# A change to a kernel

A Trainium2 kernel in Tile. Each change is traced through the code before it is run; then its result is given, and at the end why.

## The inputs

From the reference program:

~~~python
D_MODEL = 2048
BATCH = 1
SEQ = 256
DEPTH = 2
N_EVEN = (DEPTH + 1) // 2
N_ODD = DEPTH // 2
D_FF = 256 * ((8 * D_MODEL + 3 * 256 - 1) // (3 * 256))
A_WIDTH = D_MODEL
A_CHUNK = 128
A_GROUP = 128
A_HEADS = A_WIDTH // A_GROUP
B_HEAD_DIM = 64
B_WIDTH = D_MODEL
B_HEADS = B_WIDTH // B_HEAD_DIM
B_GROUPS = 4
B_HPG = B_HEADS // B_GROUPS
B_STATE = 128
B_CONV = 4
B_CHUNK = 128
B_CONV_CH = B_WIDTH + 2 * B_GROUPS * B_STATE
AB_IN = 2 * A_WIDTH + B_WIDTH + B_CONV_CH + B_HEADS
AB_MIX = A_WIDTH + B_WIDTH
ATT_HEAD_DIM = 128
N_ATT_HEADS = D_MODEL // ATT_HEAD_DIM
D_HEADS = N_ATT_HEADS // 4
C_HEADS = N_ATT_HEADS - D_HEADS
C_WIDTH = C_HEADS * ATT_HEAD_DIM
D_WIDTH = D_HEADS * ATT_HEAD_DIM
CD_IN = 3 * (C_WIDTH + D_WIDTH)
CD_MIX = C_WIDTH + D_WIDTH
C_QBLOCK = 128
MOBA_BLOCK = 256
MOBA_TOPK = 3
MOBA_QSUB = 32
kernel_name = "hybrid_gmlp_ssd_stickbreak_moba_block"
~~~

The reference program's inputs, by name, type and shape:

~~~text
x: float32 [1, 256, 2048]
c: float32 [1, 2048]
norm_mix_g: float32 [2, 2048]
norm_ffn_g: float32 [2, 2048]
ada_w: float32 [2, 2048, 12288]
ada_b: float32 [2, 12288]
ffn_w_gate: float32 [2, 2048, 5632]
ffn_w_up: float32 [2, 2048, 5632]
ffn_w_down: float32 [2, 5632, 2048]
ab_w_in: float32 [1, 2048, 9248]
ab_w_out: float32 [1, 4096, 2048]
gm_ln_g: float32 [1, 2048]
gm_ln_b: float32 [1, 2048]
gm_w_s: float32 [1, 16, 128, 128]
gm_b_s: float32 [1, 16, 128]
ssd_conv_w: float32 [1, 4, 3072]
ssd_conv_b: float32 [1, 3072]
ssd_dt_bias: float32 [1, 32]
ssd_a_log: float32 [1, 32]
ssd_d: float32 [1, 32]
ssd_norm_g: float32 [1, 2048]
cd_w_in: float32 [1, 2048, 6144]
cd_w_out: float32 [1, 2048, 2048]
moba_q_norm_g: float32 [1, 128]
moba_k_norm_g: float32 [1, 128]
~~~

## The kernel

This version passes the check below. Parts that the changes do not touch are left out, as marked.

~~~python
from collections import deque
from contextlib import ExitStack
import concourse.bass as bass
import concourse.tile as tile
from concourse import mybir
from concourse._compat import with_exitstack
F32 = mybir.dt.float32
F32R = mybir.dt.float32r
AF = mybir.ActivationFunctionType
OP = mybir.AluOpType
AX = mybir.AxisListType
PSUM = bass.MemoryType.PSUM
P = 128
S = 256
D = 2048
KT = D // P
# ... lines 17 to 24 left out
GROUPS = ((0, 4), (4, 5), (9, 7))
FGROUPS = ((0, 8), (8, 8))
FPAIRS = 6
W_AHEAD = 4000
LAGS = (2, 4, 6)
W_BUFS = 4
A_BUFS = 3
FIRST_A = (7, 8, 9)
# ... lines 33 to 39 stand in the diff
ORDER = ("x4", "v0", "x5", "v1", "x0", "v2", "x1", "v3", "x2", "z0", "x3", "z1", "z2", "z3")
LN_AT = 9
GM_AT = (9, 11, 12, 13)
SSD_AT = (12, 14, 16, 18)
@with_exitstack
def trunk(ctx: ExitStack, tc: tile.TileContext, x, c, norm_mix_g, norm_ffn_g, ada_w, ada_b,
          ffn_w_gate, ffn_w_up, ffn_w_down, ab_w_in, ab_w_out, gm_ln_g, gm_ln_b, gm_w_s, gm_b_s,
# ... lines 47 to 49 left out
    V, A, G, T = nc.vector, nc.scalar, nc.gpsimd, nc.tensor
    cst = ctx.enter_context(tc.tile_pool(name="cst", bufs=1))
    res = ctx.enter_context(tc.tile_pool(name="res", bufs=1))
    hp = ctx.enter_context(tc.tile_pool(name="hp", bufs=1))
    dram = ctx.enter_context(tc.tile_pool(name="dram", bufs=1, space=bass.MemoryType.DRAM))
    stg = ctx.enter_context(tc.tile_pool(name="stg", bufs=3))
    adp = ctx.enter_context(tc.tile_pool(name="adp", bufs=3))
    blk = ctx.enter_context(tc.tile_pool(name="blk", bufs=14))
    tmp = ctx.enter_context(tc.tile_pool(name="tmp", bufs=6))
# ... lines 59 to 66 left out
    def t2(dt=F32):
        return tmp.tile([P, 512], dt, tag="t2", name="t2", bufs=6)
    def t1(dt=F32):
        return tmp.tile([P, S], dt, tag="t1", name="t1", bufs=6)
    def small(n, name):
        return tmp.tile([P, 8], F32, tag="sm", name=name, bufs=6)[:, 0:n]
    def pm():
        return psM.tile([P, 512], F32, tag="m", name="pm")
    ident = cst.tile([P, P], F32, name="ident")
    G.memset(ident, 0.0)
    G.affine_select(out=ident, in_=ident, compare_op=OP.not_equal, fill=1.0, base=0,
                    pattern=[[-1, P]], channel_multiplier=1)
    ones = cst.tile([P, P], F32, name="ones")
    G.memset(ones, 1.0)
    both_rows = t1()
    rows1, rows2 = both_rows[:, 0:P], both_rows[:, P:S]
    more_rows = t1()
    rows3, rows4 = more_rows[:, 0:P], more_rows[:, P:S]
    for r in (rows1, rows2, rows4):
        G.memset(r, 0.0)
    crow = t1()[:, 0:P]
# ... lines 88 to 98 stand in the diff
    eps6 = cst.tile([P, 1], F32, name="eps6")
    G.memset(eps6, 1e-6)
    eps5 = cst.tile([P, 1], F32, name="eps5")
    G.memset(eps5, 1e-5)
    identR = cst.tile([HB, HB], F32R, name="identR")
    V.tensor_copy(identR, ident[0:HB, 0:HB])
    def rowview(ap):
        return ap.rearrange("l (k p) -> (l k) p", p=P)
    def small_loads():
        for dst, src in ((rows2[0:96, :], ssd_conv_w[0].rearrange("j (k p) -> (j k) p", p=P)),
                         (rows2[96:120, :], ssd_conv_b[0].rearrange("(k p) -> k p", p=P)),
                         (rows4[0:96, :], ada_b[1].rearrange("(k p) -> k p", p=P)),
# ... lines 111 to 117 left out
            nc.sync.dma_start(dst, src)
            yield
    def to_cols(rows, name):
        ps = pm()
        T.transpose(ps[:, 0:P], rows, ident)
        t = cst.tile([P, P], F32, name=name)
# ... lines 124 to 130 stand in the diff
        T.matmul(o, ah, bl, start=False, stop=False, skip_group_check=True)
        T.matmul(o, al, bh, start=False, stop=last, skip_group_check=True)
    def mm(o, a, b, first=True, last=True):
        return T.matmul(o, a, b, start=first, stop=last, skip_group_check=True)
    ct, sel = {}, {}
    with tc.high_priority(offset=100000):
        silu_c = A.activation(crow[0:KT, :], crow[0:KT, :], AF.Silu)
        psc = pm()
        T.transpose(psc[:, 0:KT], crow[0:KT, :], ident[0:KT, 0:KT])
        ct[1] = cst.tile([P, KT], F32, name="ct1")
        V.tensor_copy(ct[1], psc[:, 0:KT])
    def more_cols():
        for nr, t in crows:
            n = KT * nr
            csil = t1()[0:n, 0:P].rearrange("g (r b) -> g r b", b=nr)
            for b in range(nr):
                last = A.activation(csil[:, :, b], t[0:n, 0:P // nr], AF.Silu)
            psc = pm()
            T.transpose(psc[:, 0:n], csil.rearrange("g r b -> g (r b)"), ident[0:n, 0:n])
            ct[nr] = cst.tile([P, n], F32, name="ct%d" % nr)
            V.tensor_copy(ct[nr], psc[:, 0:n])
            sel[nr] = cst.tile([P, nr], F32, name="sel%d" % nr)
# ... lines 153 to 155 left out
    adab = [None, None]
    mod = [[cst.tile([P, KT], F32, name="mod%d_%d" % (l, i)) for i in range(6)] for l in range(2)]
    have = set()
    def ada_unit(layer, base, stride, width, dst, nr=2):
        side = 2 if nr == 1 else 1
        wide = side * width
        nk = max(1, 1024 // wide)
        row = ada_w.shape[2]
        acc = adp.tile([P, 1024], F32, tag="acc", name="acc", bufs=2)[:, 0:wide]
# ... lines 165 to 172 left out
        def end():
# ... lines 174 to 187 left out
        for g0 in range(0, KT * nr, nk):
            raw = (bt() if nr == 1 and g0 not in FIRST_A else
                   adp.tile([P, 1024], F32, tag="araw", name="araw", bufs=A_BUFS))
# ... lines 191 to 202 left out
    first_mod = []
    gate_rows = {}
    def gate_to_rows(layer, sec):
        ps = pm()
# ... lines 207 to 212 left out
    def queue_sec(layer, sec, n=1):
        bg.append(ada_unit(layer, sec * D, 1024, 1024, [(sec + i // 2, 8 * (i % 2)) for i in range(2 * n)], 2 * n))
    def group_unit(layer, sh, k0, kg, nr=2):
        return ada_unit(layer, sh * D + k0 * P, D, kg * P, [(sh, k0), (sh + 1, k0)], nr)
    def modcol(layer, sec, kt):
        return mod[layer][sec][:, kt:kt + 1]
# ... lines 219 to 223 left out
    pace, npace = [], [0]
# ... lines 225 to 240 left out
    def pump():
# ... lines 242 to 250 left out
        while rate[1] >= 1.0:
            rate[1] -= 1.0
            if not step():
                rate[1] = 0.0
        take(lag[0])
    def need(layer, sec, kt):
        while (layer, sec, kt) not in have and (landed or bg):
            if landed:
# ... lines 259 to 278 stand in the diff
        i = 0
        while i < len(ks):
            n = 2 if i + 1 < len(ks) and ks[i + 1][0] == ks[i][0] + 1 else 1
            yield ks[i:i + n]
            i += n
    later = deque()
    dense_mm = [None]
    behind = [None]
    def run_later():
        while later:
# ... lines 289 to 293 left out
    def dense_ws(w, c0, ks, ahead=W_AHEAD):
        acc = psA.tile([P, 1024], F32, tag="acc", name="accps").rearrange("p (n t) -> p n t", n=4)
        done = 0
        for run in slabs(ks):
            run_prep()
            hi, lo = wslab(w, run[0][0], len(run), c0, 512, ahead)
            ops = []
            for i, (_, (bh, bl)) in enumerate(run):
                done += 1
                ops += [(hi[:, i, :], bh, done == 1, False), (hi[:, i, :], bl, False, False),
                        (lo[:, i, :], bh, False, done == len(ks))]
            if done <= 2:
                order = [(n, o) for i in (0, 2, 1) for n in range(4) for o in ops[i:i + 1]] \
                    + [(n, o) for n in range(4) for o in ops[3:]]
            else:
                order = [(n, o) for i in range(0, len(ops), 3) for n in range(4) for o in ops[i:i + 3]]
            for n, (a, b, first, final) in order:
                dense_mm[0] = T.matmul(acc[:, n, :], a[:, n * P:(n + 1) * P], b, start=first and n % 2 == 0,
                                       stop=final, skip_group_check=True)
            if done >= min(DEFER, len(ks)):
                run_later()
# ... lines 315 to 325 stand in the diff
            full = psA.tile([P, 1024], F32, tag="acc", name="accps").rearrange("p (n t) -> p n t", n=2)
# ... lines 327 to 333 stand in the diff
            begin = head and pi == 0
            made = []
            for j, run in enumerate(part):
                if not begin:
                    run_prep()
                made.append((run, *(ready.popleft() if ready else wslab(w, run[0][0], len(run), c0, 512, ahead))))
# ... lines 340 to 346 stand in the diff
                order = [(n, j, o) for j, o in enumerate(ops) for n in range(2)]
# ... lines 348 to 367 stand in the diff
        for j in range(2):
            ps = pm()
            for i in range(2):
                for cc in range(2):
                    n = 2 * j + i
                    transpose(ps[:, i * S + cc * P:i * S + (cc + 1) * P], src[:, cc, n * P:(n + 1) * P])
            use(j, ps.rearrange("p (n t) -> p n t", n=2))
    def hslot(k):
        return (hp.tile([P, S], F32R, tag="h%d" % k, name="h%d" % k),
                hp.tile([P, S], F32R, tag="l%d" % k, name="l%d" % k))
    def split(dst, src):
        A.activation(dst[0], src, AF.Copy)
        V.tensor_tensor(dst[1], src, dst[0].bitcast(F32), op=OP.subtract)
    xr = res.tile([P, 2, D], F32, name="xr")
    def rstd_of(sqs, scale):
        ps = pm()
# ... lines 384 to 389 left out
    class Ssq:
# ... lines 391 to 393 left out
        def add(self, t):
            if self.i == 0:
                A.activation(self.acc, t, AF.Square)
            else:
                sq = t1()
                A.activation(sq, t, AF.Square)
                V.tensor_tensor(self.acc, self.acc, sq, op=OP.add)
            self.i += 1
        def rstd(self):
            ps = pm()
            for cc in range(2):
                mm(ps[:, cc:cc + 1], self.acc[:, cc * P:(cc + 1) * P], ones[:, 0:1], first=(cc == 0))
            r = cst.tile([P, 2], F32, name="rby")
            A.activation(r, ps[:, 0:2], AF.Sqrt, bias=eps6, scale=1.0 / D)
            V.reciprocal(r, r)
            return r
# ... lines 410 to 425 stand in the diff
        return g
    xs = []
    fdst = []
    def grouped(blocks, groups, layer, sh, make, finish, rates, lags, heads=None, early=0):
        hs = []
        def begin(gi):
            k0, kg = groups[gi]
            if first_mod and gi == 0 and layer == 0 and sh == 0:
                return
            need(layer, sh, k0 + kg - 1)
            if not (early and gi):
                new_pace(QUIET if sh else 0)
            hs.extend(make(k0, kg))
        for gi, (k0, kg) in enumerate(groups):
            if not (early and gi):
                begin(gi)
            last = gi == len(groups) - 1
            rate[0], lag[0] = rates[gi], lags[gi]
            ks = [(k, hs[k]) for k in range(k0, k0 + kg)] if hs else []
            for i, (dense, w, c0, dst) in enumerate(blocks):
# ... lines 446 to 448 left out
                if not ks:
                    acc = opening(w, c0, kg)
                    hs.extend(hm)
                    ks = list(enumerate(hs))
                else:
                    acc = dense(w, c0, ks, ahead=300 if gi == 0 and sh == 0 else W_AHEAD, **args)
                if dst is None:
                    if gi == 0:
                        fdst.append(tb())
                    dst = fdst[i]
                with tc.high_priority(offset=600):
                    if gi == 0:
                        A.activation(dst, acc, AF.Copy)
                    else:
                        V.tensor_tensor(dst, acc, dst, op=OP.add)
                if last:
                    finish(i)
                if gi == 0 and sh == 0 and i == 10:
                    later_cols()
            if early:
                while preps:
                    run_prep()
        return hs
    with tc.high_priority(offset=50000):
        xtok = [xr[:, i // 2, (i % 2) * 1024:(i % 2 + 1) * 1024] for i in range(4)]
        for i in range(4):
            nc.sync.dma_start(xtok[i], x[0, (i // 2) * P:(i // 2 + 1) * P, (i % 2) * 1024:(i % 2 + 1) * 1024])
# ... lines 476 to 483 stand in the diff
        for i in range(8):
            junk = t2()
            with tc.issue_after(silu_c.ins):
                A.activation(junk, xtok[i // 2][:, 512 * (i % 2):512 * (i % 2 + 1)], AF.Square,
                             accum_out=half[:, i:i + 1])
        silus = more_cols()
        V.tensor_reduce(var0, half.rearrange("p (c i) -> p c i", c=2), axis=AX.X, op=OP.add)
        r0 = small(2, "rs")
        with tc.issue_after(silus.ins):
            A.activation(r0, var0, AF.Sqrt, bias=eps6, scale=1.0 / D)
        V.reciprocal(r0, r0)
        diag = t2()[:, 0:S]
        for cc in range(2):
            V.tensor_scalar(diag[:, cc * P:(cc + 1) * P], ident, r0[:, cc:cc + 1], None, op0=OP.mult)
        for k in range(0, KT, 2):
            ps = pm()
            for j in range(2):
                for cc in range(2):
                    src = xtok[2 * cc + (k + j) // 8][:, ((k + j) % 8) * P:((k + j) % 8 + 1) * P]
# ... lines 503 to 509 stand in the diff
        pre = cst.tile([P, GROUPS[0][1]], F32, name="pre")
        V.scalar_tensor_tensor(pre, adab[0][:, KT:KT + GROUPS[0][1]], 1.0, mixg[:, 0:GROUPS[0][1]],
                               op0=OP.add, op1=OP.mult)
        with tc.issue_after(last.ins):
            psw = pm()
            for t in firsts[10:]:
                mm(psw, ident, t)
        take()
    def opening(w, c0, n):
        new_pace()
        last = {}
        def run(eng, f):
            with (tc.issue_after(last[eng]) if eng in last else ExitStack()):
                i = f()
            last[eng] = i.ins
# ... lines 525 to 531 stand in the diff
                wlast[0] = nc.sync.dma_start(raw[k], w[k * P:(k + 1) * P, c0:c0 + 512])
        def high(k):
            hi[k] = stg.tile([P, 1024], F32R, tag="hi", name="hi", bufs=3)[:, 0:512]
            run("A", lambda: A.activation(hi[k], raw[k], AF.Copy))
# ... lines 536 to 558 stand in the diff
                for c in range(4):
                    run("T", lambda: mm(acc[:, c, :], a[:, c * P:(c + 1) * P], b, first=k == 0 and i == 0 and c % 2 == 0,
                                        last=k == n - 1 and i == 2))
        with tc.high_priority(offset=50000):
            for k in range(n):
# ... lines 564 to 587 stand in the diff
        for k in range(n):
            pump()
        hm.extend(h[k] for k in range(n))
        return acc
    cols = {}
    def later_cols():
        with tc.issue_after(dense_mm[0].ins):
            cols[1] = to_cols(rows1, "cols1")
            cols[2] = to_cols(rows2, "cols2")
            adab[1] = to_cols(rows4, "adab1")
    w_in0 = ab_w_in[0]
    ssd = ctx.enter_context(tc.tile_pool(name="ssd", bufs=1))
# ... lines 600 to 604 left out
    parts0 = {"x": [(dense_ws, w_in0, XBC0 + 512 * i, xb[i]) for i in range(6)],
              "v": [(dense_as, w_in0, D + 512 * b, vt[b]) for b in range(4)],
              "z": [(dense_ws, w_in0, Z0 + 512 * g, zb[g]) for g in range(4)]}
    blocks0 = [parts0[o[0]][int(o[1])] for o in ORDER]
    def xtile(t):
# ... lines 610 to 618 stand in the diff
    dtk = st([P, 2, 2, HB], "dtk")
    atk = st([P, 2, HB], "atk")
    dte = st([P, HB], "dte")
    ath = st([HB, S], "ath", F32R)
    atl = st([HB, S], "atl", F32R)
    dcol = st([P, KT], "dcol")
    hb = st([P, 3, HB], "hb")
    def ssd_dt():
        wdt = t2().rearrange("p (k n) -> p k n", k=KT)
        with tc.issue_after(wlast[0].ins):
            nc.sync.dma_start(wdt, w_in0[:, DT0:DT0 + HB].rearrange("(k p) n -> p k n", p=P))
        wdh = t2(F32R).rearrange("p (k n) -> p k n", k=KT)
        made = A.activation(wdh, wdt, AF.Copy)
        wdl = t2(F32R).rearrange("p (k n) -> p k n", k=KT)
        V.tensor_tensor(wdl, wdt, wdh.bitcast(F32), op=OP.subtract)
# ... lines 634 to 641 left out
        for cc in range(2):
# ... lines 643 to 649 left out
        A.activation(de, de, AF.Exp, scale=-1.0)
        V.tensor_scalar(ds, de, 2.0, None, op0=OP.add)
        V.reciprocal(ds, ds)
        V.tensor_tensor(ds, ds, de, op=OP.mult)
        V.tensor_tensor(dq, ds, ds, op=OP.mult)
# ... lines 655 to 658 left out
        V.tensor_tensor(dp, dp, ds, op=OP.mult)
# ... lines 660 to 670 left out
        for cc in range(2):
# ... lines 672 to 678 left out
    def conv(t):
        s = xtile(t)
        y = t1()
        A.activation(y, s, AF.Identity, bias=cols[2][:, 96 + t:97 + t], scale=cols[2][:, 72 + t:73 + t])
        for j in (2, 1, 0):
            d = 3 - j
            V.scalar_tensor_tensor(y[:, d:S], s[:, 0:S - d], cols[2][:, j * 24 + t:j * 24 + t + 1], y[:, d:S],
                                   op0=OP.mult, op1=OP.add)
        A.activation(s, y, AF.Silu)
    def ssd_group(g):
        bT, cT = xtile(16 + g), xtile(20 + g)
        ps = pm()
        for cc in range(2):
# ... lines 692 to 698 stand in the diff
        A.activation(btok, ps[:, S:S + P], AF.Copy)
        xc = []
        for cc in range(2):
            ps = pm()
            for j in range(4):
                T.transpose(ps[:, j * P:(j + 1) * P], xtile(4 * g + j)[:, cc * P:(cc + 1) * P], ident)
            psv = ps.rearrange("p (h e) -> p h e", h=8)
            t = tmp.tile([P, 512], F32, tag="xc", name="xc", bufs=3)
            V.tensor_tensor(t.rearrange("p (h e) -> p h e", h=8), psv,
                            dtk[:, 0, cc, 8 * g:8 * g + 8, None].to_broadcast([P, 8, 64]), op=OP.mult)
            xc.append(t)
# ... lines 710 to 713 left out
        ps = pm()
# ... lines 715 to 717 left out
        for j in range(4):
# ... lines 719 to 726 left out
            for i in range(2):
                for cc in range(2):
                    cs = slice(i * S + cc * P, i * S + (cc + 1) * P)
                    A.activation(m[:, cs], bc[:, cs], AF.Relu, bias=atk[:, cc, 2 * kt + i:2 * kt + i + 1],
                                 scale=-1.0)
# ... lines 732 to 746 left out
    sums = st([P, 2, 4], "sums")
# ... lines 748 to 752 left out
        V.tensor_reduce(nmu, sums, axis=AX.X, op=OP.add)
# ... lines 754 to 759 left out
        V.tensor_reduce(rv, sqs, axis=AX.X, op=OP.add)
        A.activation(rv, rv, AF.Sqrt, bias=eps5, scale=1.0 / D)
# ... lines 762 to 767 left out
        for cc in range(2):
# ... lines 769 to 776 left out
        ps = pm()
# ... lines 778 to 797 left out
        V.tensor_tensor(zb[g], xb[g], zb[g], op=OP.mult)
# ... lines 799 to 825 left out
    for l, sec, n in ((0, 5, 1), (1, 0, 2), (1, 2, 1), (1, 3, 2), (1, 5, 1)):
# ... lines 827 to 830 left out
    ksm = [(k, hm[k]) for k in range(KT)]
    rate[0] = RATE
    for b in range(4):
        acc = dense_ws(w_in0, 512 * b, ksm)
        finish0(14 + b)
        with tc.high_priority(offset=600):
            A.activation(acc, acc, AF.Gelu_apprx_tanh)
            for h in range(4):
                V.tensor_tensor(mix(b, h), acc[:, h, :].rearrange("p (c t) -> p c t", c=2), mix(b, h), op=OP.mult)
    w_out0 = ab_w_out[0]
    def gate_tile(layer, sec, b):
        need(layer, sec, KT - 1)
# ... lines 843 to 849 stand in the diff
            xc = xr[:, cc, c0:c0 + 512]
            if scale is None:
                V.tensor_tensor(y[:, cc, :], acc[cc], g, op=OP.mult)
            else:
# ... lines 854 to 860 stand in the diff
                add(1)
# ... lines 862 to 869 stand in the diff
        else:
            for cc in range(2):
                V.scalar_tensor_tensor(y[:, cc, :], acc[:, cc, :], scale[:, cc:cc + 1], g, op0=OP.mult, op1=OP.mult)
        xc = xr[:, :, c0:c0 + 512]
        V.tensor_tensor(xc, y, xc, op=OP.add)
        for cc in range(2):
            if store:
                nc.sync.dma_start(out[0, cc * P:(cc + 1) * P, c0:c0 + 512], xr[:, cc, c0:c0 + 512])
            if stats is not None:
                stats.add(cc, b)
    class Stats:
        def __init__(self, name):
            self.part = cst.tile([P, 2, 4], F32, name="part" + name)
            self.r = cst.tile([P, 2], F32, name="rstd" + name)
            self.eps = cst.tile([P, 2], F32, name="eps" + name)
        def add(self, cc, b):
            junk = t2()
            c = slice(cc, cc + 1)
            sq = A.activation(junk, xr[:, cc, 512 * b:512 * (b + 1)], AF.Square, accum_out=self.part[:, cc, b:b + 1])
            if b == 2:
                e = self.eps[:, c]
                V.tensor_reduce(e, self.part[:, cc, 0:3], axis=AX.X, op=OP.add)
                V.tensor_scalar(e, e, 1.0 / D, 1e-6, op0=OP.mult, op1=OP.add)
                if cc == 1:
                    with tc.issue_after(sq.ins):
                        A.activation(small(1, "warm"), eps6, AF.Sqrt)
            if b == 3:
                self.sqrt = A.activation(self.r[:, c], self.part[:, cc, 3:4], AF.Sqrt, bias=self.eps[:, c],
                                         scale=1.0 / D).ins
        def end(self, cc):
            c = slice(cc, cc + 1)
            V.reciprocal(self.r[:, c], self.r[:, c])
# ... lines 902 to 912 stand in the diff
            if c * 4 >= len(self.hs) or (c, cc) in self.xn:
                return None
            t = self.xn[(c, cc)] = t2()
            src, r = xr[:, cc, 512 * c:512 * (c + 1)], self.stats.r[:, cc:cc + 1]
            if c:
                return A.activation(t, src, AF.Copy, scale=r).ins
            for i in (0, S):
                if on_dve:
                    last = V.tensor_scalar(t[:, i:i + S], src[:, i:i + S], r, None, op0=OP.mult)
                else:
                    last = A.activation(t[:, i:i + S], src[:, i:i + S], AF.Copy, scale=r)
            return last.ins
        def high(self, k, ps, dst):
            return A.activation(self.hs[k][0][:, dst], ps, AF.Identity, bias=modcol(self.layer, self.sh, k),
                                scale=self.gs[k]).ins
        def value(self, k, ps, t):
            return V.tensor_scalar(t, ps, self.gs[k], modcol(self.layer, self.sh, k), op0=OP.mult, op1=OP.add).ins
        def low(self, k, t, dst):
            h, l = self.hs[k]
            return V.tensor_tensor(l[:, dst], t, h[:, dst].bitcast(F32), op=OP.subtract).ins
        def head(self, cc):
            dst = slice(cc * P, (cc + 1) * P)
            with tc.high_priority(offset=600):
                if cc == 0:
# ... lines 937 to 953 stand in the diff
                with tc.issue_after(act):
                    if cc == 0:
                        self.stats.add(1, 3)
                        act = self.stats.sqrt
                    else:
                        act = self.scale(1, 1)
                for k in range(4):
                    t = t1()[:, 0:P]
                    with tc.issue_after(dve):
                        self.value(k, ps[k], t)
                        dve = self.low(k, t, dst)
                        if (cc, k) == (0, 2):
                            self.stats.end(1)
                self.last = act, dve
                if cc:
                    pace[:] = [self.last] * 4
        def pair(self, j, paced):
            c = j // 2
            with tc.high_priority(offset=600), ExitStack() as behind:
                behind.enter_context(tc.issue_after(dense_mm[0].ins))
                if paced:
                    for i in self.last:
                        behind.enter_context(tc.issue_after(i))
                ps = pm()
                for i in range(2):
# ... lines 979 to 991 stand in the diff
                    pace.extend([self.last] * 2)
        def queue(self, j0, n, paced=True):
            for j in range(j0, j0 + n):
                preps.append(lambda j=j: self.pair(j, paced))
    ya = []
    for k in range(KT):
        h = hslot(k)
        split([t.rearrange("p (c t) -> p c t", c=2) for t in h], mix(k // 4, k % 4))
        ya.append(h)
    for b in range(4):
        g = gate_tile(0, 2, b)
        acc = dense_as(w_out0, 512 * b, [(k, ya[k]) for k in range(KT)])
        finish0(18 + b)
        with tc.high_priority(offset=600):
            residual(acc, g, b)
    rby = ssqy.rstd()
    yb = []
    for k in range(KT):
        z = zb[k // 4][:, k % 4, :]
        h = hslot(k)
        A.activation(h[0], z, AF.Copy, scale=cols[1][:, 64 + k:65 + k])
        V.scalar_tensor_tensor(h[1], z, cols[1][:, 64 + k:65 + k], h[0].bitcast(F32), op0=OP.mult, op1=OP.subtract)
        yb.append(h)
# ... lines 1015 to 1024 stand in the diff
        new_pace(QUIET)
        n = Norm(stats, layer, sh, gcols, g0)
        with tc.high_priority(offset=600):
            n.slots(0, KT)
        n.queue(2, 6)
        return n
    def ffn_split(sg, f, a):
# ... lines 1032 to 1034 left out
        later.append(lambda: flip(sg, use))
        for n in range(4):
            a.append((f + n, (ah[:, n, :], al[:, n, :])))
    def ffn_in(layer, hf, f0, nb, a, head=None):
        ks = [(k, hf[k]) for k in range(KT)]
        for b in range(nb):
            c0 = (f0 + 4 * b) * P
            acc = dense_as(ffn_w_gate[layer], c0, ks, head=head if b == 0 else None)
# ... lines 1043 to 1045 left out
            acc = dense_as(ffn_w_up[layer], c0, ks)
            with tc.high_priority(offset=600):
                V.tensor_tensor(sg, acc, sg, op=OP.mult)
                ffn_split(sg, f0 + 4 * b, a)
    def ffn_out(layer, a, stats=None, store=False, then=None):
# ... lines 1051 to 1060 stand in the diff
            hs = normf.slots(k0, kg)
        if k0:
            preps.append(lambda: [normf.scale(k0 // 4, cc) for cc in range(2)])
        normf.queue(k0 // 2 if k0 else 2, kg // 2 if k0 else kg // 2 - 2, not k0)
        return hs
    a = []
    fblocks = []
    for b in range(FPAIRS):
        fblocks.append((dense_as, ffn_w_gate[0], 512 * b, None))
        fblocks.append((dense_as, ffn_w_up[0], 512 * b, None))
    def finishf(i):
        t = fdst[i]
        with tc.high_priority(offset=600):
# ... lines 1074 to 1084 left out
    stats = Stats("m1")
    ffn_out(0, a, stats, then=(cd_w_in[0], VD0))
    w_in1, w_out1 = cd_w_in[0], cd_w_out[0]
# ... lines 1088 to 1101 left out
    def v_block(c0, head=None):
        acc = dense_as(w_in1, c0, ks1, head=head)
        t = bt().rearrange("p (c n) -> p c n", c=2)
        with tc.high_priority(offset=600):
# ... lines 1106 to 1109 left out
    for c0, gcol in ((QD0, 80), (KD0, 81)):
        acc = dense_ws(w_in1, c0, ks1)
        t = b4()
        with tc.high_priority(offset=600):
# ... lines 1114 to 1128 left out
        ps = pm()
# ... lines 1130 to 1143 left out
        ps = pm()
# ... lines 1145 to 1148 left out
        ps = pm()
# ... lines 1150 to 1155 left out
    for g in range(3):
        acc = dense_ws(w_in1, QC0 + 512 * g, ks1)
        qT = b4()
        with tc.high_priority(offset=600):
            A.activation(qT, acc, AF.Copy, scale=SCALE)
        acc = dense_ws(w_in1, KC0 + 512 * g, ks1)
        kT = b4()
        with tc.high_priority(offset=600):
            A.activation(kT, acc, AF.Copy)
        ws = []
        for h in range(4):
# ... lines 1167 to 1184 left out
            ws.append(w)
        vc = v_block(VC0 + 512 * g)
        for h, w in enumerate(ws):
            po = pm()
            mm(po[:, 0:S], vc[:, 0, h * P:(h + 1) * P], w[:, 0:S], last=False)
            mm(po[:, P:S], vc[:, 1, h * P:(h + 1) * P], w[:, S:384], first=False)
            y_out(4 * g + h, po[:, 0:S])
    def ypair(k):
        yh, yl = ys[k // 4]
        return yh[:, k % 4, :], yl[:, k % 4, :]
    korder = list(range(12, 16)) + list(range(12))
# ... lines 1196 to 1205 stand in the diff
    ffn_in(1, norm2.hs, 0, 6, a, norm2.head)
    ffn_out(1, a)
    a = []
    ffn_in(1, norm2.hs, 24, 5, a)
    ffn_out(1, a, None, True)
_INS = ["x", "c", "norm_mix_g", "norm_ffn_g", "ada_w", "ada_b", "ffn_w_gate", "ffn_w_up", "ffn_w_down",
# ... lines 1212 to 1214 left out
def kernel(**inputs):
# ... lines 1216 to 1220 left out
    for name in _INS:
        a = _np.ascontiguousarray(inputs[name])
        arrays[f"in_{name}"] = a
        args.append(nc.dram_tensor(f"in_{name}", a.shape, mybir.dt.from_np(a.dtype), kind="ExternalInput").ap())
    args.append(nc.dram_tensor("out_0", (1, S, D), F32, kind="ExternalOutput").ap())
# ... lines 1226 to 1229 left out
~~~

## The check

Each version is built for the chip and then run in the instruction-level simulator with its race detector on. The run must end, and the outputs must be finite and agree with the reference within bounds. A version can fail by a data race, a semaphore race, a deadlock, NaN or inf, wrong values, a read of memory that it has not written, or a refusal by the build. The simulator fills memory that was never written with NaN and refuses most reads of bytes that still belong to an earlier tile. Tile gives a tile its slot at its first write; tiles of one tag take their slots in the order in which the code first writes them, while other ready work may be reordered; a deadlock over slots is found when the kernel is built.

## Change 1, to the kernel above

~~~diff
--- before.py
+++ after.py
@@ -33,7 +33,7 @@
 SMALLS_AT = 4
 QUIET = 8
 RATES = (1.3, 0.92, 0.0)
-RATE = 0.7
+RATE = 0.75
 F_RATES = (0.8, 0.62)
 R_F1 = 0.5
 DEFER = 6
@@ -88,11 +88,10 @@
     crows = [(2, t1()[:, 0:P]), (4, t1()[:, 0:P])]
     with tc.high_priority(offset=100000):
         nc.sync.dma_start(crow[0:KT, :], c[0].rearrange("(g p) -> g p", p=P))
-    def first_rows():
         for nr, t in crows:
-            nc.sync.dma_start(t[0:KT * nr, 0:P // nr], c[0].rearrange("(g r) -> g r", r=P // nr))
-        nc.sync.dma_start(rows3[0:96, :], ada_b[0].rearrange("(k p) -> k p", p=P))
-        nc.sync.dma_start(rows3[96:128, :], norm_mix_g.rearrange("l (k p) -> (l k) p", p=P))
+            nc.scalar.dma_start(t[0:KT * nr, 0:P // nr], c[0].rearrange("(g r) -> g r", r=P // nr))
+    first_rows = {8: lambda: nc.sync.dma_start(rows3[0:96, :], ada_b[0].rearrange("(k p) -> k p", p=P)),
+                  9: lambda: nc.sync.dma_start(rows3[96:128, :], norm_mix_g.rearrange("l (k p) -> (l k) p", p=P))}
     triu = cst.tile([P, P], F32, name="triu")
     G.affine_select(out=triu, in_=ones, compare_op=OP.is_ge, fill=0.0, base=0,
                     pattern=[[1, P]], channel_multiplier=-1)
@@ -124,7 +123,7 @@
         A.activation(t, ps[:, 0:P], AF.Copy)
         return t
     def transpose(dst, src):
-        T.transpose(dst, src, ident)
+        return T.transpose(dst, src, ident)
     def mm3(o, a, b, first, last):
         (ah, al), (bh, bl) = a, b
         T.matmul(o, ah, bh, start=first, stop=False, skip_group_check=True)
@@ -259,20 +258,21 @@
                 take()
             else:
                 step()
-    def wslab(w, k0, nk, c0, ncol, ahead, own=False):
+    def wslab(w, k0, nk, c0, ncol, ahead, own=False, order=(None, None)):
         with tc.high_priority(offset=ahead):
             raw = stg.tile([P, 1024], F32, tag="raw", name="raw", bufs=W_BUFS)[:, 0:nk * ncol]
             rk = raw.rearrange("p (k n) -> p k n", k=nk)
             wlast[0] = nc.sync.dma_start(rk, w[k0 * P:(k0 + nk) * P, c0:c0 + ncol].rearrange("(k p) n -> p k n", p=P))
             after = pace[2 * npace[0] - 1] if 0 < 2 * npace[0] <= len(pace) and not own else None
             npace[0] += 1
+            after = after or order
             hi = bt(F32R) if own else stg.tile([P, 1024], F32R, tag="hi", name="hi", bufs=3)[:, 0:nk * ncol]
-            with (tc.issue_after(after[0]) if after else ExitStack()):
+            with (tc.issue_after(after[0]) if after[0] else ExitStack()):
                 A.activation(hi, raw, AF.Copy)
             lo = bt(F32R) if own else stg.tile([P, 1024], F32R, tag="lo", name="lo", bufs=3)[:, 0:nk * ncol]
             if wlast[1] is None and pace:
                 after = pace[0]
-            with (tc.issue_after(after[1]) if after else ExitStack()):
+            with (tc.issue_after(after[1]) if after[1] else ExitStack()):
                 wlast[1] = V.tensor_tensor(lo, raw, hi.bitcast(F32), op=OP.subtract)
         return hi.rearrange("p (k n) -> p k n", k=nk), lo.rearrange("p (k n) -> p k n", k=nk)
     def slabs(ks):
@@ -315,11 +315,15 @@
             pump()
         return acc
     ready = deque()
-    def prefetch(w, c0):
-        for j in range(3):
-            ready.append(wslab(w, 2 * j, 2, c0, 512, W_AHEAD, own=j > 0))
+    def prefetch(w, c0, j, order=(None, None)):
+        ready.append(wslab(w, 2 * j, 2, c0, 512, W_AHEAD, own=True, order=order))
         return wlast[1].ins
-    def dense_as(w, c0, ks, ahead=W_AHEAD, head=None, tail=False):
+    held = []
+    def run_held():
+        while held:
+            with tc.issue_after(dense_mm[0].ins):
+                dense_mm[0] = held.pop(0)()
+    def dense_as(w, c0, ks, ahead=W_AHEAD, head=None, tail=False, hold=False):
         if tail:
             accs = [pm(), pm()]
         else:
@@ -327,7 +331,7 @@
             accs = [full[:, 0, :], full[:, 1, :]]
         runs = list(slabs(ks))
         parts = [runs[:2]] if head else []
-        end = len(runs) - 2 * tail
+        end = len(runs) - 3 * tail
         parts += [[r] for r in runs[2 * len(parts):end]] + ([runs[end:]] if tail else [])
         done = 0
         for pi, part in enumerate(parts):
@@ -340,7 +344,8 @@
             done += sum(len(run) for run in part)
             ops = [(r, i, x) for r in range(len(part)) for x in range(3) for i in range(len(part[r]))]
             if begin:
-                ops = [(r, i, x) for x in (0, 2, 1) for r in range(len(part)) for i in range(len(part[r]))]
+                ops = [(r, i, x) for xs in ((0, 2), (1,)) for r in range(len(part)) for i in range(len(part[r]))
+                       for x in xs]
             if len(part) > 1:
                 order = [(n, j, o) for n in range(2) for j, o in enumerate(ops)]
             else:
@@ -348,20 +353,22 @@
             for n, j, (r, i, x) in order:
                 if begin and (n, j) in ((0, 0), (0, len(ops) - 2)):
                     head(int(j > 0))
-                if begin and n == 1 and j == len(ops) // 2:
+                if begin and n == 1 and j == 8:
                     run_prep()
                 run, hi, lo = made[r]
                 bh, bl = run[i][1]
-                if len(part) > 1 and n == 1 and j == 0:
-                    behind[0] = dense_mm[0].ins
-                with (tc.issue_after(behind[0]) if behind[0] else ExitStack()):
-                    dense_mm[0] = mm(accs[n], (bl if x == 1 else bh)[:, n * P:(n + 1) * P], (lo if x == 2 else hi)[:, i, :],
-                                     first=pi == 0 and j == 0, last=pi == len(parts) - 1 and j == len(ops) - 1)
-                behind[0] = None
+                def product(n=n, j=j, i=i, x=x, bh=bh, bl=bl, hi=hi, lo=lo, last=pi == len(parts) - 1):
+                    return mm(accs[n], (bl if x == 1 else bh)[:, n * P:(n + 1) * P], (lo if x == 2 else hi)[:, i, :],
+                              first=pi == 0 and j == 0, last=last and j == len(ops) - 1)
+                if hold and len(part) > 1 and n == 1 and j >= len(ops) - 2:
+                    held.append(product)
+                    continue
+                with (tc.issue_after(dense_mm[0].ins) if len(part) > 1 and n == 1 and j == 0 else ExitStack()):
+                    dense_mm[0] = product()
             if done >= min(DEFER, len(ks)):
                 run_later()
             for _ in part:
-                if not (tail and done > len(ks) - 8):
+                if not (tail and done > len(ks) - 16):
                     pump()
         return accs if tail else full
     def flip(src, use):
@@ -410,16 +417,19 @@
     def new_pace(n=0):
         quiet[0] = n
         pace.clear()
-        npace[0] = len(ready)
-    def adaln(k, gs, sh):
-        t = t1()
+        npace[0] = len(ready) + 1 if ready else 0
+    def adaln(k, gs, sh, minus):
+        h, t = hslot(k), t1()
+        A.activation(h[0], xs[k], AF.Identity, bias=sh, scale=gs)
+        i = A.activation(t, h[0].bitcast(F32), AF.Identity, bias=minus)
         with (tc.issue_after(pace[-2][1]) if len(pace) > 1 else ExitStack()):
-            V.tensor_scalar(t, xs[k], gs, sh, op0=OP.mult, op1=OP.add)
-        h = hslot(k)
-        i = A.activation(h[0], xs[k], AF.Identity, bias=sh, scale=gs)
-        j = V.tensor_tensor(h[1], t, h[0].bitcast(F32), op=OP.subtract)
+            j = V.scalar_tensor_tensor(h[1], xs[k], gs, t, op0=OP.mult, op1=OP.subtract)
         pace.append((i.ins, j.ins))
         return h
+    def negative(layer, sec, k0, n):
+        m = cst.tile([P, n], F32, name="ns_%d_%d_%d" % (layer, sec, k0))
+        V.tensor_scalar(m, mod[layer][sec][:, k0:k0 + n], -1.0, None, op0=OP.mult)
+        return m
     def gains(layer, sec, k0, n, gcols, g0):
         g = cst.tile([P, n], F32, name="gs_%d_%d_%d" % (layer, sec, k0))
         V.tensor_tensor(g, mod[layer][sec][:, k0:k0 + n], gcols[:, g0 + k0:g0 + k0 + n], op=OP.mult)
@@ -476,8 +486,8 @@
         firsts = []
         for t in group_unit(0, 0, *GROUPS[0], nr=1):
             firsts.append(t[:, 0:512])
-            if len(firsts) == 2:
-                first_rows()
+            if len(firsts) in first_rows:
+                first_rows[len(firsts)]()
             take()
         var0 = small(2, "var0")
         half = small(8, "half")
@@ -503,7 +513,7 @@
                     o = j * S + cc * P
                     last = mm(ps[:, o:o + P], src, diag[:, cc * P:(cc + 1) * P], first=(j == 0 and cc == 0))
             for j in range(2):
-                xs.append(hp.tile([P, S], F32, tag="l%d" % (k + j), name="xs%d" % (k + j)))
+                xs.append(hp.tile([P, S], F32, tag="l%d" % (k + j + 1), name="xs%d" % (k + j)))
                 A.activation(xs[-1], ps[:, j * S:(j + 1) * S], AF.Copy)
         adab[0] = to_cols(rows3, "adab0")
         mixg = adab[0][:, 96:128]
@@ -525,7 +535,8 @@
             if eng == "T":
                 dense_mm[0] = i
             return i
-        raw, hi, lo, ps, g, h, t = {}, {}, {}, {}, {}, {}, {}
+        raw, hi, lo, g, b, h = {}, {}, {}, {}, {}, {}
+        minus, b_all = cst.tile([P, n - 1], F32, name="minus"), [None]
         def load(k):
             raw[k] = stg.tile([P, 1024], F32, tag="raw", name="raw", bufs=W_BUFS)[:, 0:512]
             with tc.issue_after(wlast[0].ins):
@@ -536,23 +547,41 @@
         def low(k):
             lo[k] = stg.tile([P, 1024], F32R, tag="lo", name="lo", bufs=3)[:, 0:512]
             wlast[1] = run("V", lambda: V.tensor_tensor(lo[k], raw[k], hi[k].bitcast(F32), op=OP.subtract))
-        def sums_of(k):
-            ps[k] = pm()
+        def sums_of(ks):
+            m = len(ks)
+            sums = pm()[:, 0:128 * m].rearrange("p (i k n) -> p i k n", i=2, k=m)
             for i in range(2):
-                j = k + i * n
-                run("T", lambda: mm(ps[k][:, i:i + 1], first_mod[0][:, j * P:(j + 1) * P], ones[:, 0:1], first=i == 0))
-        def modulation(k):
-            g[k] = cst.tile([P, 2], F32, name="open%d" % k)
-            run("V", lambda: V.tensor_scalar(g[k][:, 1:2], ps[k][:, 1:2], mixg[:, k:k + 1], pre[:, k:k + 1],
-                                             op0=OP.mult, op1=OP.add))
-            run("V", lambda: V.tensor_scalar(g[k][:, 0:1], ps[k][:, 0:1], adab[0][:, k:k + 1], None, op0=OP.add))
+                for j, k in enumerate(ks):
+                    a = first_mod[0][:, (k + i * n) * P:(k + i * n + 1) * P]
+                    run("T", lambda: mm(sums[:, i, j, :], a, ones[:, 0:64], first=i == 0 and j == 0))
+            return sums[:, :, :, 0]
+        def modulation(ks, sums):
+            k0, m = ks[0], len(ks)
+            t = cst.tile([P, 2, m], F32, name="open%d" % k0)
+            gain, shift = t[:, 0, :], t[:, 1, :]
+            if m == 1:
+                run("V", lambda: V.tensor_scalar(gain, sums[:, 1, :], mixg[:, k0:k0 + 1], pre[:, k0:k0 + 1],
+                                                 op0=OP.mult, op1=OP.add))
+            else:
+                run("V", lambda: V.tensor_tensor(gain, sums[:, 1, :], mixg[:, k0:k0 + m], op=OP.mult))
+                run("V", lambda: V.tensor_tensor(gain, gain, pre[:, k0:k0 + m], op=OP.add))
+            run("V", lambda: V.tensor_tensor(shift, sums[:, 0, :], adab[0][:, k0:k0 + m], op=OP.add))
+            for j, k in enumerate(ks):
+                g[k], b[k] = gain[:, j:j + 1], shift[:, j:j + 1]
+            b_all[0] = shift
         def operand(k):
             h[k] = hslot(k)
-            run("A", lambda: A.activation(h[k][0], xs[k], AF.Identity, bias=g[k][:, 0:1], scale=g[k][:, 1:2]))
-            t[k] = t1()
-            run("V", lambda: V.tensor_scalar(t[k], xs[k], g[k][:, 1:2], g[k][:, 0:1], op0=OP.mult, op1=OP.add))
+            run("A", lambda: A.activation(h[k][0], xs[k], AF.Identity, bias=b[k], scale=g[k]))
         def rest(k):
-            run("V", lambda: V.tensor_tensor(h[k][1], t[k], h[k][0].bitcast(F32), op=OP.subtract))
+            t = t1()
+            if k == 0:
+                run("V", lambda: V.tensor_scalar(t, xs[k], g[k], b[k], op0=OP.mult, op1=OP.add))
+                yield
+                run("V", lambda: V.tensor_tensor(h[k][1], t, h[k][0].bitcast(F32), op=OP.subtract))
+            else:
+                run("A", lambda: A.activation(t, h[k][0].bitcast(F32), AF.Identity, bias=minus[:, k - 1:k]))
+                yield
+                run("V", lambda: V.scalar_tensor_tensor(h[k][1], xs[k], g[k], t, op0=OP.mult, op1=OP.subtract))
         acc = psA.tile([P, 1024], F32, tag="acc", name="accps").rearrange("p (n t) -> p n t", n=4)
         def products(k):
             for i, (a, b) in enumerate(((hi[k], h[k][0]), (lo[k], h[k][0]), (hi[k], h[k][1]))):
@@ -564,24 +593,25 @@
                 load(k)
             high(0)
             low(0)
-            sums_of(0)
-            modulation(0)
+            one, more = sums_of([0]), sums_of(list(range(1, n)))
+            modulation([0], one)
             high(1)
             operand(0)
-            sums_of(1)
-            modulation(1)
-            rest(0)
+            low0 = rest(0)
+            next(low0)
+            modulation(list(range(1, n)), more)
+            next(low0, None)
             products(0)
+            run("V", lambda: V.tensor_scalar(minus, b_all[0], -1.0, None, op0=OP.mult))
             for k in range(1, n):
                 operand(k)
-                rest(k)
+                low_k = rest(k)
+                next(low_k)
                 if k + 1 < n:
                     high(k + 1)
-                    sums_of(k + 1)
                 low(k)
+                next(low_k, None)
                 products(k)
-                if k + 1 < n:
-                    modulation(k + 1)
         pace[:] = [(last["A"], last["V"])] * 4
         npace[0] = 1
         behind[0] = dense_mm[0].ins
@@ -610,9 +640,9 @@
         return xb[t // 4][:, t % 4, :]
     hm = []
     def make0(k0, kg):
-        gs = gains(0, 1, k0, kg, mixg, 0)
+        gs, ns = gains(0, 1, k0, kg, mixg, 0), negative(0, 0, k0, kg)
         for j in range(kg):
-            hm.append(adaln(k0 + j, gs[:, j:j + 1], modcol(0, 0, k0 + j)))
+            hm.append(adaln(k0 + j, gs[:, j:j + 1], modcol(0, 0, k0 + j), ns[:, j:j + 1]))
         if len(hm) == KT:
             ssd_dt()
         return hm[k0:]
@@ -692,7 +722,7 @@
             cs = slice(cc * P, (cc + 1) * P)
             mm(ps[:, cs], bT[:, cs], cT[:, cs], first=(cc == 0))
         T.transpose(ps[:, S:S + P], bT[:, 0:P], ident)
-        cbm = tmp.tile([P, 2, P], F32, tag="cbm", name="cbm", bufs=2)
+        cbm = tmp.tile([P, 2, P], F32, tag="cbm", name="cbm", bufs=1)
         V.tensor_tensor(cbm, ps[:, 0:S].rearrange("p (c t) -> p c t", c=2),
                         triu[:, None, :].to_broadcast([P, 2, P]), op=OP.mult)
         btok = tmp.tile([P, P], F32, tag="btok", name="btok", bufs=1)
@@ -843,7 +873,7 @@
         g = tmp.tile([P, 512], F32, tag="gate", name="gate", bufs=2)
         nc.sync.dma_start(g, gate_rows[(layer, sec)][512 * b:512 * (b + 1)].partition_broadcast(P))
         return g
-    def residual(acc, g, b, scale=None, stats=None, store=False, after=None):
+    def residual(acc, g, b, scale=None, stats=None, store=False, then=None):
         y = tb()
         c0 = 512 * b
         def add(cc):
@@ -854,7 +884,11 @@
                 V.scalar_tensor_tensor(y[:, cc, :], acc[cc], scale[:, cc:cc + 1], g, op0=OP.mult, op1=OP.mult)
             return V.tensor_tensor(xc, y[:, cc, :], xc, op=OP.add).ins
         if isinstance(acc, list):
-            with (tc.issue_after(after) if after else ExitStack()):
+            if then:
+                prefetch(*then, 0)
+                with tc.issue_after(prefetch(*then, 1)):
+                    mid = add(0)
+            else:
                 add(0)
             if store:
                 nc.sync.dma_start(out[0, 0:P, c0:c0 + 512], xr[:, 0, c0:c0 + 512])
@@ -862,8 +896,10 @@
                 nc.sync.dma_start(out[0, P:S, c0:c0 + 512], xr[:, 1, c0:c0 + 512])
             else:
                 stats.add(0, b)
+                prefetch(*then, 2, (None, mid))
                 stats.end(0)
                 stats.second = lambda: add(1)
+                stats.fourth = lambda order: prefetch(*then, 3, order)
             return
         if scale is None:
             V.tensor_tensor(y, acc, g[:, None, :].to_broadcast([P, 2, 512]), op=OP.mult)
@@ -902,11 +938,13 @@
     class Norm:
         def __init__(self, stats, layer, sh, gcols, g0):
             self.stats, self.layer, self.sh, self.gcols, self.g0 = stats, layer, sh, gcols, g0
-            self.hs, self.gs, self.xn = [], {}, {}
+            self.hs, self.gs, self.ns, self.xn = [], {}, {}, {}
         def slots(self, k0, n):
             g = gains(self.layer, self.sh + 1, k0, n, self.gcols, self.g0)
+            m = negative(self.layer, self.sh, k0, n)
             for k in range(k0, k0 + n):
                 self.gs[k] = g[:, k - k0:k - k0 + 1]
+                self.ns[k] = m[:, k - k0:k - k0 + 1]
                 self.hs.append(hslot(k))
             return self.hs[k0:k0 + n]
         def scale(self, c, cc, on_dve=False):
@@ -937,17 +975,21 @@
                     with tc.issue_after(self.stats.sqrt):
                         act = self.scale(1, 0)
                     dve = self.scale(0, 0, True)
-                    with tc.issue_after(dve):
-                        dve = self.stats.second()
                 else:
                     act, dve = self.last
                     with tc.issue_after(act):
                         act = self.scale(0, 1)
+                    dve = self.stats.fourth((self.stats.sqrt, dve))
                 two = [pm(), pm()]
                 with tc.issue_after(dense_mm[0].ins):
                     for k in range(4):
-                        transpose(two[k // 2][:, k % 2 * P:(k % 2 + 1) * P], self.xn[(0, cc)][:, k * P:(k + 1) * P])
+                        dense_mm[0] = transpose(two[k // 2][:, k % 2 * P:(k % 2 + 1) * P],
+                                                self.xn[(0, cc)][:, k * P:(k + 1) * P])
+                run_held()
                 ps = [two[k // 2][:, k % 2 * P:(k % 2 + 1) * P] for k in range(4)]
+                if cc == 0:
+                    with tc.issue_after(dve):
+                        dve = self.stats.second()
                 for k in range(4):
                     with tc.issue_after(act):
                         act = self.high(k, ps[k], dst)
@@ -979,13 +1021,15 @@
                     for cc in range(2):
                         o = ((2 * j + i) % 4) * P
                         transpose(ps[:, i * S + cc * P:i * S + (cc + 1) * P], self.xn[(c, cc)][:, o:o + P])
+                hs = [self.hs[2 * j + i] for i in range(2)]
+                for i in range(2):
+                    self.high(2 * j + i, ps[:, i * S:(i + 1) * S], slice(0, S))
                 ts = [t1(), t1()]
                 for i in range(2):
-                    self.value(2 * j + i, ps[:, i * S:(i + 1) * S], ts[i])
+                    act = A.activation(ts[i], hs[i][0].bitcast(F32), AF.Identity, bias=self.ns[2 * j + i]).ins
                 for i in range(2):
-                    act = A.activation(self.hs[2 * j + i][0], ts[i], AF.Copy).ins
-                for i in range(2):
-                    dve = self.low(2 * j + i, ts[i], slice(0, S))
+                    dve = V.scalar_tensor_tensor(hs[i][1], ps[:, i * S:(i + 1) * S], self.gs[2 * j + i], ts[i],
+                                                 op0=OP.mult, op1=OP.subtract).ins
                 self.scale(c + 1, j % 2)
                 if paced:
                     self.last = act, dve
@@ -1015,10 +1059,9 @@
     stats = Stats("f0")
     for b in range(4):
         g = gate_tile(0, 2, b)
-        acc = dense_as(w_out0, 512 * b, [(KT + k, yb[k]) for k in range(KT)], tail=b == 3)
-        after = prefetch(ffn_w_gate[0], 0) if b == 3 else None
+        acc = dense_as(w_out0, 512 * b, [(KT + k, yb[k]) for k in range(KT)], tail=b == 3, hold=b == 3)
         with tc.high_priority(offset=600):
-            residual(acc, g, b, rby, stats, after=after)
+            residual(acc, g, b, rby, stats, then=(ffn_w_gate[0], 0) if b == 3 else None)
     def norm_in(stats, layer, sh, gcols, g0):
         need(layer, sh, KT - 1)
         need(layer, sh + 1, KT - 1)
@@ -1051,10 +1094,9 @@
         for b in range(4):
             tail = b == 3 and (store or stats is not None)
             g = gate_tile(layer, 5, b)
-            acc = dense_as(ffn_w_down[layer], 512 * b, a, tail=tail)
-            after = prefetch(*then) if then and tail else None
+            acc = dense_as(ffn_w_down[layer], 512 * b, a, tail=tail, hold=tail and not store)
             with tc.high_priority(offset=600):
-                residual(acc, g, b, None, stats, store, after)
+                residual(acc, g, b, None, stats, store, then if tail else None)
     normf = Norm(stats, 0, 3, cols[1], 32)
     def makef(k0, kg):
         with tc.high_priority(offset=600):
@@ -1196,10 +1238,9 @@
     stats = Stats("f1")
     for b in range(4):
         g = gate_tile(1, 2, b)
-        acc = dense_as(w_out1, 512 * b, [(k, ypair(k)) for k in korder], tail=b == 3)
-        after = prefetch(ffn_w_gate[1], 0) if b == 3 else None
+        acc = dense_as(w_out1, 512 * b, [(k, ypair(k)) for k in korder], tail=b == 3, hold=b == 3)
         with tc.high_priority(offset=600):
-            residual(acc, g, b, None, stats, after=after)
+            residual(acc, g, b, None, stats, then=(ffn_w_gate[1], 0) if b == 3 else None)
     norm2 = norm_in(stats, 1, 3, cols[1], 3 * KT)
     rate[0] = R_F1
     a = []
~~~

### Trace

1. Hunks in diff order.
- `RATE` becomes 0.75, a pump rate.
- The two `crows` loads move to `nc.scalar`, early. The `rows3` loads move to counts 8 and 9 of `firsts`.
- `transpose` returns its instruction.
- `wslab` gains `order`, a pair of instructions.
- `prefetch` makes one slab per call, always `own`, so hi and lo come from `bt`.
- `held`/`run_held` are added. `dense_as` gets `hold`, a tail of 3 runs, and a new product order in the head part.
- `new_pace` counts one more. `adaln` builds the low part from `h - shift`. `negative` adds `ns_*` tiles in `cst`.
- `xs` moves from tag `l(k)` to `l(k+1)`.
- `opening` sums in two PSUM tiles, with `open0`, `open1` and `minus` in `cst`.
- `cbm` drops to one buffer.
- `residual` and `Norm.head` are reordered around four prefetches, and `pair` takes its low part from `h + ns`.

2. Early rows. Does anything read `rows3` or `crows` before its load is written in the code? `wide` is 2·4·128 = 1024, so `nk` is 1 and `range(0, 16, 1)` gives 16 trips. `firsts[10:]` is read later, so counts 8 and 9 occur. Both loads precede `to_cols(rows3, ...)`, and rows 0:96 with 96:128 fill all 128. The `crows` loads precede `more_cols`, which reads exactly `t[0:n, 0:P // nr]`. First writes of tag `t1` keep the order both, more, crow, crows. Closed by those ranges.

3. `xs` shift. `V.scalar_tensor_tensor(h[k][1], xs[k], g[k], t, ...)` reads `xs[k]` and writes `l_k`. Under the old tag the output would wait for its own input to be released. Now `xs[0]` sits in `l1` and `xs[15]` in `l16`.
- k=0: `l0` is empty.
- k=1: `l1` waits for `xs[0]`, read by `operand(0)` and `rest(0)`, both earlier in the code.
- k=4 in `adaln`: `l4` holds `xs[3]`, last read in `rest(3)`.
- k=15: `l15` holds `xs[14]`, `l16` holds the input.
No wait points forward.

4. Opening sums. `pm()[:, 0:128 * m]` as (2, m, 64) takes 128 columns for m=1 and 384 for m=3; 384·4 = 1536 bytes lie in one bank. Only i=0, j=0 has the start flag; it clears the bank's bits, and the other products write disjoint 64-column ranges once each, so they overwrite. That is the PSUM page's rule in the Trainium skill. All 64 columns equal the sum over the partitions; column 0 is read. Weights reach column (3+4)·128+128 = 1024 of `first_mod`, as before.
Gain is `sums*mixg + pre` with `pre = (adab+1)*mixg`, the former formula. `b_all[0]` ends as the 3-wide shift of k=1..3; `minus` is [P, 3] and is written after `products(0)`, before `rest(1)` reads `minus[:, 0:1]`. Each instruction has at most one PSUM input. Values and writers agree.

5. Opening chains. V runs low0, modulation0, t0, modulation of 1..3, low of h0, minus, low1, rest1. ACT runs hi0, hi1, h0, h1, t1, hi2. T runs all sums, then products 0, 1, 2, 3. hi3 takes the slot of hi0 (three buffers), freed by `products(0)`, which depends on none of the later V or ACT work. `raw` has four buffers for n=4. No cycle.

6. Algebra of the low part: `gs*x - (h - shift)` equals `(gs*x + shift) - h`. In `pair`, `ts` is `h + ns`, and `ns` is minus the shift. `negative` reads `mod[layer][sh]` when slots are made; `norm_in` needs both sections to KT-1, and `begin` calls `need(layer, sh, k0 + kg - 1)` before `make`, the same span as `kg` columns. The fp32 rounding of `h - shift` is of fp32 size. Fine.

7. Tail of three runs. `made` holds 3 hi and 3 lo at once; tags `hi` and `lo` have 3 buffers each, so the fit is exact. Earlier parts release theirs through matmuls already traced. For 16 chunks, runs=8 and end=5; the last part has 6 chunks and 18 ops.

8. Held products. Are late-bound names safe? `product` binds n, j, i, x, operands and `last`; `pi`, `ops` and `accs` stay closure names, but the held part is the last, so `pi` and `ops` keep their values after the loop. `j >= 16` on n=1 leaves two x=2 products, reading the last slab's `lo` and the last high operands. The stop flag is on the second, which runs last.
`add(1)` reads `acc[1]`; it is `stats.second`, now traced after `run_held()`. So the read sees the complete sum.

9. Could holding them starve a slot? Order on T: transposes of `xn[(0,0)]`, then the held pair. The transposes need scale(0,0), sqrt, `add(0)`, and `add(0)` follows the lo of prefetch 1. Prefetch needs `raw` (four buffers, released by its splits) and `bt`, not tag `lo`. That is why slab 0 is now `own`.
`blk` has 14 slots: hi and lo of four slabs make 8, plus y makes 9. If the unseen helpers draw all of these from `blk`, the held pair pins one activation tile, giving 10. For the second FFN part, 20 chunks occupy about 10 tiles, but all except the held high tile are freed by non-held products. The exact helper lines are left out; nothing printed makes a cycle.

10. PSUM slots in `head(0)`. Formerly `second()` released `acc[1]` before `two`; now `two = [pm(), pm()]` is written while `acc[1]` lives. `acc[0]` is freed after `add(0)`. Three `m` banks suffice; with only two, the held products would wait for the transposes and these for `acc[1]`. The count of `psM` stands in lines left out. Eight banks less two-bank `psA` tiles leaves room for four; this is a residual risk, not a shown failure.

11. Fourth slab. `head(0)` pops two of three ready slabs (part 0), `head(1)` at j=10 of 12 appends the fourth, parts 1 and 2 pop the third and fourth. Products use the right slab. `self.stats.sqrt`, `dve` and `mid` are `.ins` values, ACT first and V second, matching `after[0]` and `after[1]`; None gives an `ExitStack`. `new_pace` at 4 only shifts pacing edges.

12. Space. `l16` adds 256·4 = 1024 bytes; `cbm` gives back 2·128·4 = 1024. The `ns_*`, `minus` and `open` tiles add a few hundred bytes at most; the total cannot be formed from the printed lines. `cbm` with one buffer: the next group's first write waits only for readers traced earlier. `behind` left unused loses an ordering hint, not a data dependency.

13. Forecast: no fault found. The riskiest new access is `add(1)` reading `acc[1]` after deferred products; the line `run_held()` ahead of `self.stats.second()` closes it. Remaining doubt lies in the unseen `psM` count and the small `cst` growth. The version should pass.

Verdict before the run: it passes the check (chance of passing: 77 in 100).

### Result

The version passed the check.

## Why change 1 passed

A near version deadlocked:

~~~text
DeadlockException: Deadlock detected!
Tile araw_469 (needed by I-470, InstDMACopy from kernel.py::195) is waiting for a slot of tag 'araw' (without tag= or offset=, a tile's tag is its name) of pool 'adp' (bufs=3); all of that tag's slots are held by araw_463, araw_465, araw_467.
Tile l1_399 (needed by I-407, InstTensorScalarPtr from kernel.py::584) is waiting for a slot of tag 'l1' (without tag= or offset=, a tile's tag is its name) of pool 'hp' (bufs=1); all of that tag's slots are held by xs1_239.
[cut]
~~~

From that version to this one:

~~~diff
--- before.py
+++ after.py
@@ -514,5 +514,5 @@
                     last = mm(ps[:, o:o + P], src, diag[:, cc * P:(cc + 1) * P], first=(j == 0 and cc == 0))
             for j in range(2):
-                xs.append(hp.tile([P, S], F32, tag="l%d" % (k + j), name="xs%d" % (k + j)))
+                xs.append(hp.tile([P, S], F32, tag="l%d" % (k + j + 1), name="xs%d" % (k + j)))
                 A.activation(xs[-1], ps[:, j * S:(j + 1) * S], AF.Copy)
         adab[0] = to_cols(rows3, "adab0")
@@ -723,5 +723,5 @@
             mm(ps[:, cs], bT[:, cs], cT[:, cs], first=(cc == 0))
         T.transpose(ps[:, S:S + P], bT[:, 0:P], ident)
-        cbm = tmp.tile([P, 2, P], F32, tag="cbm", name="cbm", bufs=2)
+        cbm = tmp.tile([P, 2, P], F32, tag="cbm", name="cbm", bufs=1)
         V.tensor_tensor(cbm, ps[:, 0:S].rearrange("p (c t) -> p c t", c=2),
                         triu[:, None, :].to_broadcast([P, 2, P]), op=OP.mult)
~~~

The easiest place to break is the low part of an operand. In `rest(k)` for k ≥ 1, `V.scalar_tensor_tensor(h[k][1], xs[k], g[k], t, ...)` writes the tile of tag `l%d` for k while it reads `xs[k]`, and pool `hp` has `bufs=1`. `adaln` has the same shape.

The rule comes from the code and the message: a tile's slot frees only after all its accessors, so an output cannot take the slot of a tile that its own instruction still reads. The near version kept `tag="l%d" % (k + j)`, and its message says `l1_399` waits while `xs1_239` holds the slot: `xs[1]` sat in `l1`. The instruction is this one in `rest(1)`: the message places I-407 at `kernel.py::584`, and counted from the hunk that starts at line 547 of the changed file, that line is the `V.scalar_tensor_tensor` of `rest`; the repair changes no line count. The `araw` wait is likely a consequence, as the output is cut. Index 0 was safe, since its last step reads `t` and `h[0][0]`, not `xs[0]`.

`tag="l%d" % (k + j + 1)` closes it: `xs[0]` sits in `l1`, and its reads in `operand(0)` and `rest(0)` come earlier in the code; `l0` starts empty and `xs[15]` goes to `l16`. The kernel before the change had the old tag too, protected by its two steps: `t` was made from `xs[k]`, then the low part from `t` and `h[k][0]`.

On a chip. No chip run of this version is shown, and a pass in the simulator leaves that open.

The trace in hindsight. The forecast was right. Step 3 decided it: it states that under the old tag the output waits for its own input, and walks the shifted slots for k = 0, 1, 4 and 15. Step 13 ranks `add(1)` as the riskiest access instead; the near run points to step 3's place.

One step is loose. Step 11 says "head(0) pops two of three ready slabs"; the popping is done by `dense_as` in `made.append(...)`, two for part 0, before `head(0)` is called.

Steps 9, 10 and 12 rested on left-out lines: the helpers drawing on `blk`, the number of `psM` banks, the space total. The pass settles that these fit in this build; it does not give the bank count.

To carry over. When a two-step computation is fused so that one instruction reads an old tile and writes a new one, check whether the two share a tag with `bufs=1`: the new tile then waits for a release that its own instruction must bring.
